# A change to a kernel

A Trainium2 kernel in Tile. Each change is traced through the code before it is run; then its result is given, and at the end why.

## The inputs

From the reference program:

~~~python
D_MODEL = 1024
BATCH = 1
SEQ = 512
DEPTH = 1
D_MIX = 2 * D_MODEL
N_GROUPS_MIX = 4
GROUP_W = D_MIX // N_GROUPS_MIX
HEAD_DIM = 64
Q_BLOCK = 128
EPS = 1e-6
NEG_INF = -1e30
TINY = 1e-30
FOX_HEADS = GROUP_W // HEAD_DIM
FOX_F_BIAS_INIT = 2.0
SSM_HEADS = GROUP_W // HEAD_DIM
SSM_STATE = 128
SSM_GROUPS = 2
SSM_CONV = 4
SSM_CHUNK = 128
SSM_CONV_DIM = GROUP_W + 2 * SSM_GROUPS * SSM_STATE
DT_MIN = 1e-3
DT_MAX = 1e-1
NSA_HEADS = GROUP_W // HEAD_DIM
NSA_KV_HEADS = 2
NSA_REP = NSA_HEADS // NSA_KV_HEADS
NSA_KV_W = NSA_KV_HEADS * HEAD_DIM
CMP_BLOCK = 32
CMP_STRIDE = 16
CMP_HIDDEN = 2 * HEAD_DIM
SEL_BLOCK = 64
SEL_TOPK = 16
WINDOW = 512
SEL_FORCE = 1e9
MEM_TOKENS = 256
MEM_HEADS = 4
MEM_HEAD_DIM = GROUP_W // MEM_HEADS
REL_BUCKETS = 32
REL_MAX_DIST = 128
FOX_COLS = 4 * GROUP_W + FOX_HEADS
SSM_COLS = GROUP_W + SSM_CONV_DIM + SSM_HEADS
NSA_COLS = 2 * GROUP_W + 6 * NSA_KV_W + 3 * NSA_HEADS
MEM_COLS = 2 * GROUP_W
_drawn_inputs = setup_inputs
def setup_inputs(seed: int = 0) -> dict:
    key = jax.random.key(seed)
    ks = jax.random.split(key, 20)
    f32 = jnp.float32
    def nrm(k, shape, scale):
        return scale * jax.random.normal(k, shape, f32)
    dt = jnp.exp(jax.random.uniform(ks[7], (DEPTH, SSM_HEADS), f32, math.log(DT_MIN), math.log(DT_MAX)))
    return {
        'x': nrm(ks[0], (BATCH, SEQ, D_MODEL), 1.0),
        'mem': nrm(ks[1], (BATCH, MEM_TOKENS, D_MODEL), 1.0),
        'norm_g': 1.0 + nrm(ks[2], (DEPTH, D_MODEL), 0.02),
        'w_in': nrm(ks[3], (DEPTH, D_MODEL, IN_COLS), D_MODEL ** -0.5),
        'fox_f_bias': FOX_F_BIAS_INIT + nrm(ks[4], (DEPTH, FOX_HEADS), 0.5),
        'ssm_conv_w': nrm(ks[5], (DEPTH, SSM_CONV, SSM_CONV_DIM), SSM_CONV ** -0.5),
        'ssm_conv_b': nrm(ks[6], (DEPTH, SSM_CONV_DIM), 0.02),
        'ssm_dt_bias': dt + jnp.log(-jnp.expm1(-dt)),
        'ssm_a_log': jnp.log(jax.random.uniform(ks[8], (DEPTH, SSM_HEADS), f32, 1.0, 16.0)),
        'ssm_d': 1.0 + nrm(ks[9], (DEPTH, SSM_HEADS), 0.1),
        'ssm_norm_g': 1.0 + nrm(ks[10], (DEPTH, GROUP_W), 0.02),
        'nsa_cmp_pe': nrm(ks[11], (DEPTH, 2, CMP_BLOCK, HEAD_DIM), 0.02),
        'nsa_cmp_w1': nrm(ks[12], (DEPTH, 2, CMP_BLOCK * HEAD_DIM, CMP_HIDDEN), (CMP_BLOCK * HEAD_DIM) ** -0.5),
        'nsa_cmp_w2': nrm(ks[13], (DEPTH, 2, CMP_HIDDEN, HEAD_DIM), CMP_HIDDEN ** -0.5),
        'rel_bias_table': nrm(ks[14], (REL_BUCKETS, NSA_HEADS), 0.5),
        'mem_norm_g': 1.0 + nrm(ks[15], (DEPTH, D_MODEL), 0.02),
        'w_mem_kv': nrm(ks[16], (DEPTH, D_MODEL, 2 * GROUP_W), D_MODEL ** -0.5),
        'w_out': nrm(ks[17], (DEPTH, D_MIX, D_MODEL), D_MIX ** -0.5),
        'final_norm_g': 1.0 + nrm(ks[18], (D_MODEL,), 0.02),
    }
def setup_inputs(seed=0):
    import zlib
    import numpy as np
    out = dict(_drawn_inputs(seed))
    spreads = {}
    factors = {'norm_g': 4.187,
     'ssm_conv_b': 30.344,
     'ssm_norm_g': 47.416,
     'nsa_cmp_pe': 37.022,
     'rel_bias_table': 3.498,
     'mem_norm_g': 8.0,
     'final_norm_g': 8.477,
     'ssm_d': 8.0}
    for name, (base, spread) in spreads.items():
        noise = np.random.default_rng([zlib.crc32(name.encode()), seed]).standard_normal(out[name].shape)
        drawn = base * np.exp(spread * noise) if base else spread * noise
        out[name] = __import__('jax').numpy.asarray(drawn.astype(out[name].dtype))
    for name, factor in factors.items():
        out[name] = (out[name] * factor).astype(out[name].dtype)
    return out
~~~

## The kernel

This version passes the check below. Parts that the changes do not touch are left out, as marked.

~~~python
import math
from contextlib import ExitStack
import numpy as np
import concourse.bass as bass
import concourse.tile as tile
from concourse import mybir
from concourse._compat import with_exitstack
FT = mybir.dt.float32
FR = mybir.dt.float32r
BF = mybir.dt.bfloat16
AF = mybir.ActivationFunctionType
OP = mybir.AluOpType
S, D, M = 512, 1024, 256
KT = D // 128
BIG = 1e30
EPS = 1e-6
BTW = 528
RVW = 656
# ... lines 19 to 24 stand in the diff
    + [("fq", 0), ("fk", 0), ("fq", 1), ("fk", 1), ("fg", 0), ("fq", 2), ("fk", 2), ("fg", 1),
       ("fq", 3), ("fk", 3), ("fg", 2), ("fg", 3)]
    + [("mk", 0), ("mq", 0), ("mk", 1), ("mq", 1), ("mk", 2), ("mg", 0), ("mk", 3)] + [("mv", i) for i in range(4)]
    + [("mq", 2), ("mg", 1), ("mq", 3), ("mg", 2), ("mg", 3)]
    + [("kc", 0), ("vc", 0), ("ks", 0), ("kw", 0), ("nq", 0)]
    + [("nq", 1), ("ng", 0), ("wo0", 0), ("wo0", 1), ("wo0", 2), ("wo0", 3), ("nq", 2),
       ("ng", 1), ("wo3", 0), ("wo3", 1), ("nq", 3), ("ng", 2)]
# ... lines 32 to 36 left out
class Sched:
    def __init__(self, ready):
# ... lines 39 to 41 left out
        self.clock = 0.0
        self.vec = 0.0
        self.spent = 0.0
    def add(self, key, gen):
        self.todo.append((key, gen))
    def fill(self, force=False):
        if not self.todo or not (force or self.ready(self.todo[0][0])):
            return False
        key, gen = self.todo[0]
        try:
            c = next(gen)
            self.clock += c
            self.spent += c
        except StopIteration:
            self.todo.pop(0)
            self.done.add(key)
        return True
    def need(self, key):
        while key not in self.done:
            self.fill(True)
    def wait(self, lat):
        t = self.clock + lat
# ... lines 64 to 69 stand in the diff
        return self.vec + lat
    def pipeline(self, steps, stages, depth, weight, quota):
        n = len(stages)
        at = [0] * n
        due = {}
        total = sum(weight(x) for x in steps)
        base, seen = self.spent, 0.0
        while at[-1] < len(steps):
            best = None
            for k in range(n - 1, -1, -1):
                i = at[k]
                if i >= len(steps) or (k and i >= at[k - 1]) or (k == 0 and i - at[-1] >= depth):
                    continue
                t = due.get((k, i), 0.0)
                if t <= self.clock:
                    best = (t, k, i)
                    break
                if best is None or t < best[0]:
                    best = (t, k, i)
            t, k, i = best
            if t > self.clock:
                if self.fill():
                    continue
                self.clock = t
            if k == 0:
                while self.spent - base < quota * seen / total and self.fill():
                    pass
                seen += weight(steps[i])
            r = stages[k](steps[i])
            due[k + 1, i] = self.ran(*r)
            at[k] += 1
@with_exitstack
# ... lines 102 to 108 stand in the diff
    ctx.enter_context(tc.manual_schedule())
    def G(name, dt=FT, w=512, p=128):
        return sb.tile([p, w], dt, name=name, tag="g", bufs=NG)
    def B4(name, shape, dt=FT):
        return sb.tile(shape, dt, name=name, tag="b4", bufs=8)
    def C1(name, shape, dt=FT):
        return sb.tile(shape, dt, name=name)
    def SM(name, w):
        return sb.tile([128, w], FT, name=name, tag="sm", bufs=20)
    def MD(name, w):
        return sb.tile([128, w], FT, name=name, tag="md", bufs=6)
    def PS(name):
        return ps.tile([128, 512], FT, name=name, tag="ps", bufs=8)
    raw, wh, wl, state = {}, {}, {}, {"load": 0, "split": 0, "next": 0}
    def load(n):
# ... lines 124 to 130 stand in the diff
            i = state["split"]
# ... lines 132 to 139 stand in the diff
        i = state["next"]
        assert ORDER[i] == key, (ORDER[i], key)
        state["next"] += 1
        split(i + 3)
        load(i + 5)
        return wh.pop(i), wl.pop(i)
    vec = C1("vec", [128, 120])
    nc.sync.dma_start(out=vec, in_=I["vec"])
    xt = [G(f"xt{k}") for k in range(KT)]
    for k in range(KT):
        nc.sync.dma_start(out=xt[k], in_=I["xT"][:, k, :])
        if k in (0, 2, 5):
            load({0: 1, 2: 2, 5: 3}[k])
    xn = [B4("xn", [128, D]) for t in range(4)]
    for t in range(4):
        nc.sync.dma_start(out=xn[t], in_=I["xn"][t])
    cst = C1("cst", [128, 788])
    nc.sync.dma_start(out=cst, in_=I["cst"])
    ident, U, cmask, ind = cst[:, 0:128], cst[:, 128:256], cst[:, 256:768], cst[:, 768:776]
    m4, cgi = cst[0:64, 776:780], cst[0:64, 780:788]
    v_ng, v_mg = vec[:, 0:8], vec[:, 8:16]
    v_cw, v_cb = vec[:, 16:48], vec[:, 48:56]
    v_d, v_sg = vec[:, 56:60], vec[:, 60:64]
    v_pe = vec[:, 64:96]
    v_fd, v_al = vec[:, 96:112], vec[:, 112:120]
    ones = C1("ones", [128, 128])
    V.memset(ones, 1.0)
    nhalf = C1("nhalf", [128, 8])
    V.memset(nhalf, -0.5)
    def rsq(src, n, scale, name, r=None):
        v = SM(name + "v", n)
        V.tensor_scalar(out=v, in0=src, scalar1=scale, scalar2=EPS, op0=OP.mult, op1=OP.add)
        r = SM(name + "r", n) if r is None else r
        P.tensor_tensor(out=r, in0=v, in1=nhalf[:, :n], op=OP.pow)
# ... lines 174 to 184 left out
    pw = PS("pw")
    for i in range(WARM):
        T.matmul(pw, warm[:, :128], warm, start=True, stop=True)
    s4f = G("s4")
    P.memset(s4f, 0.0)
    fv = [G(f"fv{t}") for t in range(4)]
    nv = C1("nv", [128, 4, 296])
    uh, ul, hh, hl = [], [], [], []
    for k in range(KT):
        uh.append(G("uh", FR))
        A.activation(uh[k], xt[k], AF.Copy, scale=v_ng[:, k:k + 1])
# ... lines 196 to 203 stand in the diff
        for t in range(4):
            A.activation(xn[t], xn[t], AF.Square, accum_out=ss[:, t:t + 1])
        rsq(ss, 4, 1.0 / D, "rx", rx)
    def proj_b(name, n, per, width):
        pb = [PS("pb") for t in range(4)]
        for i in range(n):
            h_, l_ = get((name, i))
# ... lines 211 to 213 left out
            for x, w_ in (("h", h_), ("l", l_)):
                if name == "bv" and i == 2 and x == "l":
                    norm_x()
                for k in ks_:
                    cs = slice((k - i * per) * width, (k - i * per + 1) * width)
                    for t in range(4):
                        tk = slice(t * 128, (t + 1) * 128)
# ... lines 221 to 226 left out
    def norm_x():
        pr = PS("pr")
        bcast_rows(pr, rx, 4)
        for k in range(KT + 2):
            if k < KT:
                V.scalar_tensor_tensor(out=xt[k], in0=xt[k], scalar=v_ng[:, k:k + 1], in1=pr, op0=OP.mult, op1=OP.mult)
                hh.append(G("hh", FR))
                A.activation(hh[k], xt[k], AF.Copy)
            if k > 1:
                hl.append(G("hl", FR))
                (P if k % 2 else V).tensor_tensor(out=hl[k - 2], in0=xt[k - 2], in1=hh[k - 2].bitcast(FT), op=OP.subtract)
    def scaled(t, out_, in_):
        if t % 2:
            A.activation(out_, in_, AF.Copy, scale=rx[:, t:t + 1])
# ... lines 241 to 246 left out
    for i in range(4):
        nc.sync.dma_start(out=mt[i].rearrange("p (k m) -> p k m", k=2), in_=I["memT"][:, 2 * i:2 * i + 2, :])
    mn = [B4("mn", [128, D]) for _ in range(2)]
    for t in range(2):
        nc.sync.dma_start(out=mn[t], in_=I["mn"][t])
# ... lines 252 to 255 left out
    def ready(key):
        return not key[0].startswith("wo") or (int(key[0][2]), 3) in o_hl
    bg = Sched(ready)
    R = {}
    def tile_a(key, sink, h=None, width=512):
        h_, l_ = get(key)
        p = PS("pj")
        hi, lo = h if h else (hh, hl)
        for k in range(KT):
            cs = slice(k * 128, (k + 1) * 128)
            three(p[:, :width], (h_[:, cs], l_[:, cs]), (hi[k], lo[k]), k == 0, k == KT - 1, width)
            yield 3 * 0.43 * width
        sink(p[:, :width], key)
    def s_split(scale, width=512):
        def sink(p, key):
            if width == 512:
                hi, lo = G("qh", FR), G("ql", FR)
            else:
                t = G("qh", FR)
                hi, lo = t[:, :width], t[:, width:2 * width]
            if scale == 1.0:
                A.copy(out=hi, in_=p)
                V.tensor_tensor(out=lo, in0=p, in1=hi.bitcast(FT), op=OP.subtract)
            else:
                A.activation(hi, p, AF.Copy, scale=scale)
                V.scalar_tensor_tensor(out=lo, in0=p, scalar=scale, in1=hi.bitcast(FT), op0=OP.mult, op1=OP.subtract)
# ... lines 282 to 287 stand in the diff
            x, y = slice(64 * a, 64 * a + 64), slice(64 - 64 * a, 128 - 64 * a)
            A.activation(L[a][x], p[x], AF.Copy, scale=-0.125)
        for a in range(2):
            x, y = slice(64 * a, 64 * a + 64), slice(64 - 64 * a, 128 - 64 * a)
            V.scalar_tensor_tensor(out=L[a][y], in0=p[x], scalar=-0.125, in1=L[a][x].bitcast(FT),
                                   op0=OP.mult, op1=OP.subtract)
    def split_k(p, Rs, lo, cs, scale):
        for a in range(2):
            x, y = slice(64 * a, 64 * a + 64), slice(64 - 64 * a, 128 - 64 * a)
            A.activation(Rs[a][x, cs], p[x], AF.Copy, scale=scale)
        for a in range(2):
            x, y = slice(64 * a, 64 * a + 64), slice(64 - 64 * a, 128 - 64 * a)
            V.scalar_tensor_tensor(out=lo[x, cs], in0=p[x], scalar=scale, in1=Rs[a][x, cs].bitcast(FT),
# ... lines 301 to 306 stand in the diff
    def qk(p, L, Rs, lo, a, qs, cs):
        hs = slice(64 * a, 64 * a + 64)
        T.matmul(p, L[a][:, qs], Rs[a][:, cs], start=True, stop=False)
        T.matmul(p, L[a][hs, qs], lo[hs, cs], start=False, stop=True)
    def s_fq(p, key):
        s_q(p, key)
        M = [G("M", FR) for _ in range(2)]
        for a in range(2):
            x, y = slice(64 * a, 64 * a + 64), slice(64 - 64 * a, 128 - 64 * a)
            h = 2 * key[1] + a
            A.activation(M[a][x], p[x], AF.Copy, scale=-0.125)
# ... lines 318 to 323 stand in the diff
            A.activation(Rs[a][x], p[x], AF.Copy)
            V.tensor_copy(out=lo[a][y], in_=cr[y].bitcast(FT))
        for a in range(2):
            x, y = slice(64 * a, 64 * a + 64), slice(64 - 64 * a, 128 - 64 * a)
            V.tensor_copy(out=Rs[a][y], in_=p[x])
# ... lines 329 to 334 stand in the diff
        R[key] = g
    def put_o(mixer, j, o):
        hi, lo = G("oh", FR), G("ol", FR)
        A.copy(out=hi, in_=o)
        P.tensor_tensor(out=lo, in0=o, in1=hi.bitcast(FT), op=OP.subtract)
        o_hl[mixer, j] = (hi, lo)
    acc = []
    def load_acc():
        for t in range(4):
            acc.append(sb.tile([128, D], FT, name="acc", tag="b4", bufs=8))
            nc.sync.dma_start(out=acc[t], in_=I["xn"][t])
    fin = {}
    def finish(t, cc):
        if not fin:
            fin["g"] = B4("fgn", [128, D])
            nc.sync.dma_start(out=fin["g"], in_=I["fng"])
            for u in range(4):
                fin[u] = SM("fs", 4)
        cs = slice(cc * 256, (cc + 1) * 256)
        a = acc[t]
        sq = G("sq", FT, 256)
        A.activation(sq, a[:, cs], AF.Square, accum_out=fin[t][:, cc:cc + 1])
        if cc < 3:
            P.tensor_tensor(out=a[:, cs], in0=a[:, cs], in1=fin["g"][:, cs], op=OP.mult)
        else:
            s1 = SM("s1", 1)
            V.tensor_reduce(out=s1, in_=fin[t], axis=mybir.AxisListType.X, op=OP.add)
            r = rsq(s1, 1, 1.0 / D, "rf")
# ... lines 363 to 365 left out
            A.activation(a[:, 512:1024], a[:, 512:1024], AF.Copy, scale=r)
            nc.sync.dma_start(out=out[t][:, 512:1024], in_=a[:, 512:1024])
    def out_proj(mixer, cc):
# ... lines 369 to 371 left out
        for t in range(4):
            p = PS("po")
            for f in range(4):
                hi, lo = o_hl[mixer, t if mixer == 1 else f]
                tk = slice(f * 128, (f + 1) * 128) if mixer == 1 else slice(t * 128, (t + 1) * 128)
                cs = slice(f * 256, (f + 1) * 256)
# ... lines 378 to 383 stand in the diff
    adders = {
        "fq": lambda k: tile_a(k, s_fq),
        "fk": lambda k: tile_a(k, s_fk),
        "fg": lambda k: tile_a(k, s_gate),
        "nq": lambda k: tile_a(k, s_q),
        "ng": lambda k: tile_a(k, s_gate),
        "z": lambda k: tile_a(k, s_gate),
        "mq": lambda k: tile_a(k, s_split(-(128 ** -0.5))),
        "mg": lambda k: tile_a(k, s_gate),
# ... lines 393 to 397 left out
    sp = C1("sp", [128, 4, 16])
    dA = C1("dA", [128, 32])
    gat = C1("gat", [128, 4, 24])
    def smalls():
        y = SM("y", 64).rearrange("p (t c) -> p t c", t=4)
        V.tensor_tensor(out=y, in0=nv[:, :, 256:272], in1=v_fd[:, None, :].to_broadcast([128, 4, 16]), op=OP.add)
        V.tensor_scalar(out=y[:, :, 0:8], in0=y[:, :, 0:8], scalar1=-1.0, scalar2=None, op0=OP.mult)
        e = SM("e", 64).rearrange("p (t c) -> p t c", t=4)
        V.scalar_tensor_tensor(out=e, in0=y, scalar=-1.0, in1=y, op0=OP.mult, op1=OP.max)
        A.activation(e, e, AF.Exp, scale=-1.0)
        z = SM("z", 64).rearrange("p (t c) -> p t c", t=4)
        V.tensor_scalar(out=z, in0=e, scalar1=2.0, scalar2=None, op0=OP.add)
        V.reciprocal(z, z)
        V.tensor_tensor(out=z, in0=z, in1=e, op=OP.mult)
        z2 = SM("z2", 64).rearrange("p (t c) -> p t c", t=4)
        V.tensor_tensor(out=z2, in0=z, in1=z, op=OP.mult)
        V.tensor_scalar(out=e, in0=z2, scalar1=1.0 / 17, scalar2=None, op0=OP.mult)
        for n in (15, 13, 11, 9, 7, 5, 3):
            V.scalar_tensor_tensor(out=e, in0=e, scalar=1.0 / n, in1=z2, op0=OP.add, op1=OP.mult)
        V.scalar_tensor_tensor(out=e, in0=e, scalar=1.0, in1=z, op0=OP.add, op1=OP.mult)
        V.tensor_scalar(out=y, in0=y, scalar1=0.0, scalar2=None, op0=OP.max)
        V.scalar_tensor_tensor(out=sp, in0=e, scalar=2.0, in1=y, op0=OP.mult, op1=OP.add)
# ... lines 420 to 423 left out
        V.scalar_tensor_tensor(out=dA.rearrange("p (t h) -> p t h", t=4), in0=sp[:, :, 8:16], scalar=-1.0,
                               in1=ea[:, None, :].to_broadcast([128, 4, 8]), op0=OP.mult, op1=OP.mult)
        A.activation(gat, nv[:, :, 272:296], AF.Tanh, scale=0.5)
        V.tensor_scalar(out=gat, in0=gat, scalar1=1.0, scalar2=0.5, op0=OP.add, op1=OP.mult)
    def fox_bias():
        s4 = s4f.rearrange("p (t c) -> p t c", t=4)
        p = PS("pd")
        for t in range(4):
            for u in range(t + 1):
                T.matmul(p[:, t * 128:(t + 1) * 128], s4[:, u, :], U if u == t else ones, start=u == 0, stop=u == t)
        cr = G("cr", FR)
        A.activation(cr, p, AF.Copy, scale=-1.0)
        for r in (slice(32, 64), slice(96, 128)):
            V.scalar_tensor_tensor(out=cr[r], in0=p[r], scalar=-1.0, in1=cr[r].bitcast(FT),
                                   op0=OP.mult, op1=OP.subtract)
        return cr
    def softmax_neg(p, w, mask, nm, sm_, name):
        t = G(name, FT, w) if w > 64 else SM(name, w)
        V.tensor_tensor_reduce(out=t, in0=p, in1=mask, scale=1.0, scalar=BIG / 10, op0=OP.add, op1=OP.min, accum_out=nm)
        A.activation(t, t, AF.Exp, scale=-1.0, bias=nm, accum_out=sm_)
# ... lines 444 to 451 left out
    def transposes(blocks, pts):
        i = 0
        while i < len(blocks):
            n = min(4, len(blocks) - i)
            p = PS("pT")
            for k in range(n):
                T.transpose(p[:, k * 128:(k + 1) * 128], blocks[i + k], ident)
            pt = G("pt", FT, n * 128)
# ... lines 460 to 463 left out
    def fox():
        st = {}
        def s1(s):
            j, b = s
            if b == 0:
                bg.need(("fk", j))
            if b >= 2 and j < 3:
                bg.need((("fq", "fk")[b - 2], j + 1))
            L, Ms = R["fq", j]
            Rs, lo = R["fk", j]
            w = (b + 1) * 128
            qs = slice(b * 128, (b + 1) * 128)
            nm, sm_ = SM("nm", 2), SM("sm", 2)
            pr = []
            for a in range(2):
                p = PS("pS")
                T.matmul(p[:, :w], L[a][:, qs], Rs[a][:, :w], start=True, stop=False)
                T.matmul(p[:, :w], Ms[a][:, qs], lo[a][:, :w], start=False, stop=True)
                pr.append(softmax_neg(p[:, :w], w, cmask[:, 512 - w:], nm[:, a:a + 1], sm_[:, a:a + 1], "pF"))
            rs = SM("rs", 2)
            V.reciprocal(rs, sm_)
# ... lines 485 to 498 stand in the diff
            if b == 0:
                st["o"] = PS("pO")
            o = st["o"]
            for k in range(b + 1):
                for a in range(2):
                    T.matmul(o[64 * a:64 * a + 64, b * 128:(b + 1) * 128],
# ... lines 505 to 511 stand in the diff
            if b == 3:
                bg.need(("fg", j))
                of = G("of")
                V.scalar_tensor_tensor(out=of, in0=o, scalar=0.5, in1=R.pop(("fg", j)), op0=OP.mult, op1=OP.mult)
# ... lines 516 to 522 stand in the diff
    oneh = B4("oneh", [33, RVW])
    nc.sync.dma_start(out=oneh, in_=I["onehot"])
    tb = C1("tb", [33, 8])
    nc.sync.dma_start(out=tb[0:32], in_=I["rel"])
    V.memset(tb[32:33], -BIG)
    w2 = C1("w2", [128, 2, 64])
    nc.sync.dma_start(out=w2, in_=I["w2"])
    w1 = []
    def load_w1():
        for j in range(2):
            w1.append([B4("w1", [128, 8, 128]) for _ in range(2)])
            for h in range(2):
                nc.sync.dma_start(out=w1[j][h], in_=I["w1"][j, :, h * 8:(h + 1) * 8, :])
    def rel_bias():
        sbv = G("rvs", FT, 512), G("rvt", FT, 512)
        for i in range(2):
            p = PS("prv")
            cs = slice(i * 328, (i + 1) * 328)
            T.matmul(p[:8, :328], tb, oneh[:, cs], start=True, stop=True)
            A.activation(sbv[i][:8, :328], p[:8, :328], AF.Copy, scale=-1.0)
# ... lines 543 to 546 left out
                nc.sync.dma_start(out=rows[j][a], in_=bass.AP(tensor=src.tensor, offset=src.offset,
                                                              ap=[[0, 128], [1, RVW]]))
            yield 0
    def bias_tile(j):
        t = B4("bt", [128, 2, BTW])
        for a in range(2):
            src = rows[j][a]
# ... lines 554 to 564 stand in the diff
        x = B4("xst", [128, 2, 512])
        V.tensor_copy(out=x[0:64, 0, :], in_=t[0:64])
        V.tensor_copy(out=x[64:128, 1, 0:511], in_=t[64:128, 1:512])
        nc.sync.dma_start(out=x[64:128, 0, 0:511], in_=t[0:64, 1:512])
        nc.sync.dma_start(out=x[0:64, 1, :], in_=t[64:128, :])
        xst[key[0]] = x
    def compress():
# ... lines 572 to 578 stand in the diff
            x = xst.pop(nm)
            xp.append(B4("xp", [128, 16, 64]))
            P.memset(xp[j][:, :, 62:64], 0.0)
            for c2 in range(2):
                for g in range(2):
                    P.tensor_tensor(
                        out=xp[j][:, c2 * 8:(c2 + 1) * 8, g * 31:(g + 1) * 31],
# ... lines 586 to 588 left out
        bg.wait(7000)
        p = PS("pcm")
# ... lines 591 to 596 left out
        V.scalar_tensor_tensor(out=th, in0=th, scalar=1.0, in1=p[:, :128], op0=OP.add, op1=OP.mult)
        bg.clock += 4400
        bg.wait(2500)
        p = PS("pct")
        T.transpose(p[:, :128], th, ident)
        tt = MD("tt", 128)
        V.tensor_copy(out=tt, in_=p[:, :128])
        bg.wait(2000)
        ps_ = [tt[:, 0:62], tt[:, 64:126]]
# ... lines 606 to 612 stand in the diff
        A.activation(vcm[0:31], q[:31, :128], AF.Copy, scale=0.5)
    def nsa():
        st, bts = {}, {}
        def s1(s):
            j, b, a = s
            if b == 0 and a == 0:
                bg.need(("nq", j))
                if j == 0:
                    bg.need(("kw", 0))
                    bg.need(("nq", 0))
                    bts[0] = bias_tile(0)
                if j < 3:
                    bts[j + 1] = bias_tile(j + 1)
            if b == 2 and j < 3:
                bg.need(("nq", j + 1))
            bt = bts[j]
            L = R["nq", j]
            Rw, low = R["kw", 0]
            w = (b + 1) * 128
# ... lines 632 to 649 stand in the diff
            tw = softmax_neg(p2[:, :w], w, bt[:, a, 512 - w:512], nm[:, 2:3], sm_[:, 2:3], "pN")
            V.tensor_scalar(out=rs, in0=sm_, scalar1=1e-30, scalar2=None, op0=OP.max)
            V.reciprocal(rs, rs)
            gc = a * 4 + j
            V.tensor_tensor(out=rs, in0=rs, in1=gat[:, b, gc:gc + 17:8], op=OP.mult)
            pcp = SM("pcp", 32)
            V.memset(pcp, 0.0) if nc_ < 32 else None
            V.tensor_scalar(out=pcp[:, :nc_], in0=tc_, scalar1=rs[:, 0:1], scalar2=None, op0=OP.mult)
# ... lines 658 to 664 stand in the diff
            pts = []
            blocks = [t[:, k * 128:(k + 1) * 128] for t in (ts, tw) for k in range(b + 1)]
            transposes(blocks, pts)
            p = PS("pT")
            T.transpose(p[:32, :128], pcp, ident)
# ... lines 670 to 676 stand in the diff
                return 0, 0, 0
            if b == 0:
                st["o"] = PS("pO")
            o = st["o"]
            pa = [st.pop((j, b, x)) for x in range(2)]
            os_ = [o[64 * x:64 * x + 64, b * 128:(b + 1) * 128] for x in range(2)]
            for x in range(2):
                T.matmul(os_[x], vcm[:, x * 64:(x + 1) * 64], pa[x][1][:32], start=True, stop=False)
            for br in range(2):
                for k in range(b + 1):
                    for x in range(2):
# ... lines 688 to 694 stand in the diff
                return 0, 0, 0
            o = st.pop(("e", s))
            if b == 3:
                bg.need(("ng", j))
                of = G("of")
                V.scalar_tensor_tensor(out=of, in0=o, scalar=0.5, in1=R.pop(("ng", j)), op0=OP.mult, op1=OP.mult)
# ... lines 701 to 710 stand in the diff
        V.memset(cb[:, 0:3], 0.0)
        A.copy(out=cb[:, 3:515], in_=p)
        A.activation(y, p, AF.Identity, scale=cwh[:, i * 4 + 3:i * 4 + 4], bias=cbh[:, i:i + 1])
        for k in range(3):
            V.scalar_tensor_tensor(out=y, in0=cb[:, k:k + 512], scalar=cwh[:, i * 4 + k:i * 4 + k + 1], in1=y,
                                   op0=OP.mult, op1=OP.add)
        th = G("th")
        A.activation(th, y, AF.Tanh)
        V.scalar_tensor_tensor(out=y, in0=th, scalar=1.0, in1=y, op0=OP.add, op1=OP.mult)
        xs[i] = y
    cwh = C1("cwh", [128, 32])
    V.tensor_scalar(out=cwh, in0=v_cw, scalar1=0.5, scalar2=None, op0=OP.mult)
    cbh = C1("cbh", [128, 8])
    V.tensor_scalar(out=cbh, in0=v_cb, scalar1=0.5, scalar2=None, op0=OP.mult)
    umask = C1("umask", [128, 128])
    V.tensor_scalar(out=umask, in0=U, scalar1=BIG, scalar2=-BIG, op0=OP.mult, op1=OP.add)
    def ssm_pre():
        pa = PS("pa")
        T.matmul(pa[:, 0:32], U, dA, start=True, stop=True)
        T.matmul(pa[:, 32:64], ones, dA, start=True, stop=True)
        nacs, dte, decR = (C1(n, [128, 32]) for n in ("nacs", "dte", "decR"))
        V.tensor_scalar(out=nacs, in0=pa[:, 0:32], scalar1=-1.0, scalar2=None, op0=OP.mult)
        V.tensor_tensor(out=dte, in0=pa[:, 32:64], in1=nacs, op=OP.add)
# ... lines 734 to 736 left out
        V.tensor_copy(out=dA2[:, 0:32], in_=dA)
        V.tensor_copy(out=dA2[:, 32:64], in_=dA)
        bg.wait(1000)
        pa = PS("pa")
        T.matmul(pa[:64, :128], dA2, U, start=True, stop=True)
        ar = sb.tile([64, 128], FR, name="ar", tag="md", bufs=6)
        A.copy(out=ar, in_=pa[:64, :128])
        V.tensor_tensor(out=ar[32:64], in0=pa[32:64, :128], in1=ar[32:64].bitcast(FT), op=OP.subtract)
        bd = G("bd", FR)
        V.tensor_tensor(out=bd[:64].rearrange("p (i l) -> p i l", i=4),
                        in0=ar.bitcast(FT)[:, None, :].to_broadcast([64, 4, 128]),
                        in1=m4[:, :, None].to_broadcast([64, 4, 128]), op=OP.mult)
        cgs = B4("cgs", [64, 8, 128], FR)
        V.tensor_copy(out=cgs, in_=cgi[:, :, None].to_broadcast([64, 8, 128]))
        return nacs, dte, decR, bd, cgs
    def ssm():
        bg.need(("z", 3))
# ... lines 754 to 756 left out
        V.tensor_copy(out=dtv.rearrange("p (t h) -> p t h", t=4), in_=sp[:, :, 8:16])
        prev = None
        st = {}
        def s1(c):
            ck = slice(c * 128, (c + 1) * 128)
            prs = []
            for g in range(2):
                pr = PS("pR")
                T.matmul(pr, cgs[:, c * 2 + g, :], bd[:64], start=True, stop=True)
                prs.append(pr)
            pg = PS("pG")
            for g in range(2):
                T.matmul(pg[:, g * 128:(g + 1) * 128], xs[4 + g][:, ck], xs[6 + g][:, ck], start=True, stop=True)
            pt = PS("pX")
            for j in range(4):
                T.transpose(pt[:, j * 128:(j + 1) * 128], xs[j][:, ck], ident)
            if c < 3:
                pb_ = PS("pB")
# ... lines 775 to 791 left out
            if c < 3:
                bt = G("bt", FT, 256)
                A.copy(out=bt, in_=pb_[:, :256])
                xde = G("xde")
                P.tensor_tensor(out=xde.rearrange("p (h d) -> p h d", h=8),
                                in0=xdt.rearrange("p (h d) -> p h d", h=8), in1=hb(dte, c), op=OP.mult)
            for g in range(2):
                m = mt[g]
                for i in range(4):
                    h = c * 8 + g * 4 + i
                    A.activation(m[:, i * 128:(i + 1) * 128], m[:, i * 128:(i + 1) * 128], AF.Exp, bias=nacs[:, h:h + 1])
                mv = m.rearrange("p (h l) -> p h l", h=4)
                V.tensor_tensor(out=mv, in0=mv, in1=pg[:, None, g * 128:(g + 1) * 128].to_broadcast([128, 4, 128]),
                                op=OP.mult)
                if c:
# ... lines 807 to 813 stand in the diff
            old = prev
            if c < 3:
                pst = PS("pst")
                for g in range(2):
                    T.matmul(pst[:, g * 256:(g + 1) * 256], bt[:, g * 128:(g + 1) * 128], xde[:, g * 256:(g + 1) * 256],
                             start=True, stop=True)
                new = G("prev")
                if c == 0:
                    V.tensor_copy(out=new, in_=pst)
                else:
                    nvw = new.rearrange("p (h d) -> p h d", h=8)
                    V.tensor_tensor(out=nvw, in0=prev.rearrange("p (h d) -> p h d", h=8), in1=hb(decR, c), op=OP.mult)
# ... lines 826 to 832 stand in the diff
            po = PS("pY")
            for j in range(4):
                for a in range(2):
                    h = 2 * j + a
                    T.matmul(po[64 * a:64 * a + 64, j * 128:(j + 1) * 128], xdt[:, h * 64:(h + 1) * 64],
                             mt[j // 2][:, (h % 4) * 128:(h % 4 + 1) * 128], start=True, stop=c == 0)
# ... lines 839 to 845 left out
            for j in range(4):
                jc = slice(j * 128, (j + 1) * 128)
                V.scalar_tensor_tensor(out=yc[:, jc], in0=xs[j][:, ck], scalar=v_d[:, j:j + 1], in1=po[:, jc],
                                       op0=OP.mult, op1=OP.add)
            for j in range(4):
                jc = slice(j * 128, (j + 1) * 128)
                V.scalar_tensor_tensor(out=yc[:, jc], in0=yc[:, jc], scalar=0.5, in1=R["z", j][:, ck],
                                       op0=OP.mult, op1=OP.mult)
            A.activation(sq, yc, AF.Square)
            for g in range(2):
                P.tensor_tensor(out=sq[:, g * 256:g * 256 + 128], in0=sq[:, g * 256:g * 256 + 128],
                                in1=sq[:, g * 256 + 128:g * 256 + 256], op=OP.add)
# ... lines 858 to 871 stand in the diff
            bcast_rows(pr, r, 2)
            of, hi, lo = G("of"), G("oh", FR), G("ol", FR)
            V.tensor_tensor(out=of.rearrange("p (g j l) -> p g j l", g=2, j=2),
                            in0=yc.rearrange("p (g j l) -> p g j l", g=2, j=2),
                            in1=pr[:, :256].rearrange("p (g l) -> p g l", g=2)[:, :, None, :].to_broadcast([128, 2, 2, 128]),
                            op=OP.mult)
            A.copy(out=hi, in_=of)
# ... lines 879 to 885 stand in the diff
    mh, ml = [], []
    def mem_r():
        ms = SM("ms", 2)
        for t in range(2):
            A.activation(mn[t], mn[t], AF.Square, accum_out=ms[:, t:t + 1])
        return rsq(ms, 2, 1.0 / D, "rm")
    def prep_mem(r):
        pr = PS("prm")
        bcast_rows(pr, r, 2)
        for i in range(4):
            hi, lo = G("mh", FR), G("ml", FR)
            for k in range(2):
                cs = slice(k * 256, (k + 1) * 256)
# ... lines 899 to 901 left out
            P.tensor_tensor(out=lo, in0=mt[i], in1=hi.bitcast(FT), op=OP.subtract)
            for k in range(2):
                mh.append(hi[:, k * 256:(k + 1) * 256])
                ml.append(lo[:, k * 256:(k + 1) * 256])
            yield 0
    def mem_v():
        p = [PS("pmv") for _ in range(2)]
        mvt = [G("mv") for _ in range(2)]
        for i in range(4):
            h_, l_ = get(("mv", i))
            for k2 in range(2):
                k = 2 * i + k2
                cs = slice(k2 * 512, (k2 + 1) * 512)
                for t in range(2):
                    tk = slice(t * 128, (t + 1) * 128)
# ... lines 917 to 920 left out
        R["mv"] = mvt
    def mem():
        st = {}
        def s1(s):
            j, b2 = s
            bg.need(("mq", min(j + b2, 3)))
            qh, ql = R["mq", j]
            kh, kl = R["mk", j]
            p = PS("pS")
            for i in range(2):
                qs = slice((2 * b2 + i) * 128, (2 * b2 + i + 1) * 128)
                three(p[:, i * 256:(i + 1) * 256], (qh[:, qs], ql[:, qs]), (kh, kl), True, True, 0)
            nm, sm_, rs = SM("nm", 2), SM("sm", 2), SM("rs", 2)
            V.tensor_reduce(out=nm, in_=p.rearrange("p (i m) -> p i m", i=2), axis=mybir.AxisListType.X, op=OP.min)
            t = G("pM")
            for i in range(2):
                cs = slice(i * 256, (i + 1) * 256)
                A.activation(t[:, cs], p[:, cs], AF.Exp, scale=-1.0, bias=nm[:, i:i + 1], accum_out=sm_[:, i:i + 1])
            V.reciprocal(rs, sm_)
            for i in range(2):
# ... lines 941 to 947 stand in the diff
            for k in range(2):
                for i in range(2):
                    T.transpose(p[:, (k * 2 + i) * 128:(k * 2 + i + 1) * 128],
                                t[:, i * 256 + k * 128:i * 256 + (k + 1) * 128], ident)
# ... lines 952 to 958 stand in the diff
            if b2 == 0:
                st["o"] = PS("pO")
            o = st["o"]
            for k in range(2):
# ... lines 963 to 969 stand in the diff
            if b2 == 1:
                bg.need(("mg", j))
                of = G("of")
                V.scalar_tensor_tensor(out=of, in0=o, scalar=0.5, in1=R.pop(("mg", j)), op0=OP.mult, op1=OP.mult)
# ... lines 974 to 985 stand in the diff
    adders.update(extra)
    seen_mv = False
    for key in ORDER[7:]:
        if key[0] == "mv":
            if not seen_mv:
                bg.add(("mv", 0), mem_v())
                seen_mv = True
            continue
        if key == ("fg", 2):
            bg.add(("memx", 0), prep_mem(rm))
        if key == ("fg", 2):
            bg.add(("rel", 0), rel_bias())
        bg.add(key, adders[key[0]](key))
    bg.need(("fq", 0))
    bg.wait(1500)
    cr = fox_bias()
    bg.need(("fk", 0))
    bg.wait(5000)
# ... lines 1004 to 1008 left out
    bg.need(("nq", 1))
    nsa()
    ssm()
    while bg.todo:
        bg.fill(True)
# ... lines 1014 to 1018 left out
def _layout(a):
# ... lines 1020 to 1036 left out
    wst = np.zeros((len(ORDER), 128, 1024), w.dtype)
    for i, (k, j) in enumerate(ORDER):
        if k == "bv":
            wst[i] = bv[2 * j:2 * j + 2].transpose(1, 0, 2).reshape(128, 1024)
        elif k == "bc":
            wst[i, :, :888] = bc[3 * j:3 * j + 3].transpose(1, 0, 2).reshape(128, 888)
        elif k == "mv":
            wst[i] = mv[2 * j:2 * j + 2].transpose(1, 0, 2).reshape(128, 1024)
        elif k == "mk":
            wst[i] = ta(wm, r(0, j))
        elif k[:2] == "wo":
            m = wo[rows[int(k[2])]].reshape(4, 128, 1024)[:, :, 256 * j:256 * (j + 1)]
            wst[i] = m.transpose(1, 0, 2).reshape(128, 1024)
        else:
            cols = {"fq": lambda: r(FOX, j), "fk": lambda: r(FOX + 512, j), "fg": lambda: r(FOX + 1536, j),
# ... lines 1052 to 1055 left out
                    "ks": lambda: r(NSA + 768, 0), "kw": lambda: r(NSA + 1024, 0),
                    "mq": lambda: r(MEM, j), "mg": lambda: r(MEM + 512, j)}[k]()
            wst[i] = ta(w, cols)
# ... lines 1059 to 1063 left out
    vec = np.concatenate([
# ... lines 1065 to 1082 left out
    return {
        "wst": wst,
# ... lines 1085 to 1088 left out
        "cst": cst, "vec": c(vec), "onehot": oneh, "rel": c(f["rel_bias_table"]),
# ... lines 1090 to 1093 left out
def build(nc, arrays, dbg=None):
    I = {n: nc.dram_tensor("in_" + n, v.shape, mybir.dt.from_np(v.dtype), kind="ExternalInput").ap()
         for n, v in arrays.items()}
    out = nc.dram_tensor("out_0", (4, 128, 1024), FT, kind="ExternalOutput").ap()
    with tile.TileContext(nc) as tc:
        block_kernel(tc, I, out, dbg)
# ... lines 1100 to 1107 left out
~~~

## The check

Each version is built for the chip and then run in the instruction-level simulator with its race detector on. The run must end, and the outputs must be finite and agree with the reference within bounds. A version can fail by a data race, a semaphore race, a deadlock, NaN or inf, wrong values, a read of memory that it has not written, or a refusal by the build. The simulator fills memory that was never written with NaN and refuses most reads of bytes that still belong to an earlier tile. Tile gives a tile its slot at its first write; tiles of one tag take their slots in the order in which the code first writes them, while other ready work may be reordered; a deadlock over slots is found when the kernel is built. The race detector takes semaphore waits and drains, with what follows from them, as order. Queue order serves between TensorE's matmuls and transposes, except in the row-tile case below; on another engine it does not order a compute instruction's write after an earlier compute instruction's read, whatever the distance. It also counts as data races, when nothing orders them, two engines on one PSUM bank and 32-partition quadrant, reads included; two matmuls from different row tiles of one tiling mode into one bank and quadrant; and two Pool instructions in which different Q7 cores both read or both write the same 16 partitions, the cores being counted from each operand's start partition. A wait on an engine's compute instruction covers its earlier compute instructions. Most reads of SBUF or PSUM bytes last written under another tensor's name are refused, padding included.

## Change 1, to the kernel above

~~~diff
--- before.py
+++ after.py
@@ -19,6 +19,12 @@
 LAST = 1
 WARM = 14
 QF, QM, QN, QS = 70e3, 50e3, 130e3, 8e3
+DF, DM, DN, DS = 5, 4, 5, 3
+F1, F2, F3 = 2000, 1500, 600
+N1, N2, N3 = 2500, 2000, 600
+M1, M2, M3 = 3000, 1500, 600
+S1, S2, S3, S4 = 2500, 1500, 2500, 2000
+VQ, VK, VG, VC, VO = 1300, 3000, 700, 2600, 350
 FOX, SSM, NSA, MEM = 0, 2056, 3600, 5416
 ORDER = (
     [("bv", i) for i in range(4)] + [("bc", i) for i in range(3)]
@@ -64,6 +70,8 @@
         while self.clock < t:
             if not self.fill():
                 self.clock = t
+    def load(self, cost):
+        self.vec = max(self.vec, self.clock) + cost
     def ran(self, pe, vec, lat):
         self.clock += pe
         self.vec = max(self.vec, self.clock) + vec
@@ -102,7 +110,7 @@
 def block_kernel(ctx, tc, I, out, dbg=None):
     nc = tc.nc
     V, A, P, T = nc.vector, nc.scalar, nc.gpsimd, nc.tensor
-    NG = 50
+    NG = 49
     sb = ctx.enter_context(tc.tile_pool(name="sb", bufs=1))
     ps = ctx.enter_context(tc.tile_pool(name="ps", bufs=8, space=bass.MemoryType.PSUM))
     dr = ctx.enter_context(tc.tile_pool(name="dr", bufs=1, space=bass.MemoryType.DRAM))
@@ -124,7 +132,11 @@
         while state["load"] < min(n, len(ORDER)):
             i = state["load"]
             raw[i] = sb.tile([128, 1024], FT, name="raw", bufs=3)
-            nc.sync.dma_start(out=raw[i], in_=I["wst"][i])
+            if i == 0:
+                for h in range(2):
+                    nc.sync.dma_start(out=raw[i][:, h * 512:(h + 1) * 512], in_=I["wst"][i, :, h * 512:(h + 1) * 512])
+            else:
+                nc.sync.dma_start(out=raw[i], in_=I["wst"][i])
             state["load"] += 1
     def split(n):
         while state["split"] < min(n, len(ORDER)):
@@ -132,8 +144,9 @@
             load(i + 1)
             wh[i] = sb.tile([128, 1024], FR, name="wh", bufs=4)
             wl[i] = sb.tile([128, 1024], FR, name="wl", bufs=4)
-            A.activation(wh[i], raw[i], AF.Copy)
-            P.tensor_tensor(out=wl[i], in0=raw[i], in1=wh[i].bitcast(FT), op=OP.subtract)
+            for h in ((slice(0, 512), slice(512, 1024)) if i == 0 else (slice(0, 1024),)):
+                A.activation(wh[i][:, h], raw[i][:, h], AF.Copy)
+                P.tensor_tensor(out=wl[i][:, h], in0=raw[i][:, h], in1=wh[i].bitcast(FT)[:, h], op=OP.subtract)
             del raw[i]
             state["split"] += 1
     def get(key):
@@ -196,8 +209,8 @@
         ul.append(G("ul", FR))
         V.scalar_tensor_tensor(out=ul[k], in0=xt[k], scalar=v_ng[:, k:k + 1], in1=uh[k].bitcast(FT),
                                op0=OP.mult, op1=OP.subtract)
-        if k % 2:
-            split(min(k // 2 + 1, 2))
+        if k in (0, 3):
+            split(1 if k == 0 else 2)
     rx = C1("rx", [128, 4])
     def stat_x():
         ss = SM("ss", 4)
@@ -282,6 +295,7 @@
             R[key] = (hi, lo)
         return sink
     def s_q(p, key):
+        bg.load(VQ)
         L = [G("L", FR) for _ in range(2)]
         R[key] = L
         for a in range(2):
@@ -301,6 +315,7 @@
                                    op0=OP.mult, op1=OP.subtract)
             V.tensor_scalar(out=Rs[a][y, cs], in0=p[x], scalar1=scale, scalar2=None, op0=OP.mult)
     def s_k(p, key):
+        bg.load(VK)
         Rs, lo = [G("Rk", FR) for _ in range(2)], G("Rl", FR)
         split_k(p, Rs, lo, slice(0, 512), 1.0)
         R[key] = (Rs, lo)
@@ -318,6 +333,7 @@
             A.activation(M[a][y], ind[y, h:h + 1].to_broadcast([64, 512]), AF.Copy)
         R[key] = (R[key], M)
     def s_fk(p, key):
+        bg.load(VK)
         Rs, lo = [G("Rk", FR) for _ in range(2)], [G("Rl", FR) for _ in range(2)]
         for a in range(2):
             x, y = slice(64 * a, 64 * a + 64), slice(64 - 64 * a, 128 - 64 * a)
@@ -329,6 +345,7 @@
             V.tensor_tensor(out=lo[a][x], in0=p[x], in1=Rs[a][x].bitcast(FT), op=OP.subtract)
         R[key] = (Rs, lo)
     def s_gate(p, key):
+        bg.load(VG)
         g = G("sg")
         A.activation(g, p, AF.Tanh, scale=0.5)
         V.scalar_tensor_tensor(out=g, in0=g, scalar=1.0, in1=p, op0=OP.add, op1=OP.mult)
@@ -378,6 +395,7 @@
                 three(p[:, :256], (hi[:, tk], lo[:, tk]), (h_[:, cs], l_[:, cs]), f == 0, f == 3, 256)
                 yield 3 * 107
             a = acc[t][:, cc * 256:(cc + 1) * 256]
+            bg.load(VO)
             V.tensor_tensor(out=a, in0=a, in1=p[:, :256], op=OP.add)
             if mixer == LAST:
                 finish(t, cc)
@@ -485,14 +503,14 @@
             for a in range(2):
                 V.tensor_scalar(out=pr[a], in0=pr[a], scalar1=rs[:, a:a + 1], scalar2=None, op0=OP.mult)
             st[s] = pr
-            return 4 * max(107, 0.42 * w), 4.0 * w + 250, 1.4 * w + 2000
+            return 4 * max(107, 0.42 * w), 4.0 * w + 250, 1.4 * w + F1
         def s2(s):
             j, b = s
             pr = st[s]
             pts = []
             transposes([pr[a][:, k * 128:(k + 1) * 128] for a in range(2) for k in range(b + 1)], pts)
             st[s] = pts
-            return 218 * (b + 1), 300 * (b + 1), 1500
+            return 218 * (b + 1), 300 * (b + 1), F2
         def s3(s):
             j, b = s
             pts = st.pop(s)
@@ -505,7 +523,7 @@
                              fv[k][:, (2 * j + a) * 64:(2 * j + a + 1) * 64], pts[a * (b + 1) + k],
                              start=k == 0, stop=k == b)
             st["e", s] = o
-            return 274 * (b + 1), 0, 600
+            return 274 * (b + 1), 0, F3
         def s4(s):
             j, b = s
             o = st.pop(("e", s))
@@ -516,7 +534,7 @@
                 put_o(0, j, of)
                 del R["fq", j], R["fk", j]
             return 0, 0, 0
-        bg.pipeline([(j, b) for j in range(4) for b in range(4)], [s1, s2, s3, s4], 5,
+        bg.pipeline([(j, b) for j in range(4) for b in range(4)], [s1, s2, s3, s4], DF,
                     lambda s: s[1] + 2, QF)
     rv = dr.tile([8, RVW], FT, name="rv")
     rows = [[dr.tile([128, RVW], FT, name=f"rows{j}_{a}") for a in range(2)] for j in range(4)]
@@ -554,11 +572,17 @@
             nc.sync.dma_start(out=t[:, a, :], in_=bass.AP(tensor=src.tensor, offset=src.offset + 127,
                                                           ap=[[RVW - 1, 128], [1, BTW]]))
         return t
-    kcx = [C1("kx0", [128, 544], FR), C1("kx1", [128, 544], FR)], C1("kxl", [128, 544], FR)
+    kcx = [C1("kx0", [128, 672], FR), C1("kx1", [128, 672], FR)], C1("kxl", [128, 672], FR)
     vcm = C1("vcm", [32, 128])
     def s_ks(p, key):
-        split_k(p, kcx[0], kcx[1], slice(32, 544), 1.0)
+        bg.load(VK)
+        split_k(p, kcx[0], kcx[1], slice(160, 672), 1.0)
     xst = {}
+    def s_kw(p, key):
+        s_k(p, key)
+        Rs, lo = R[key]
+        for d, x in zip((kcx[0][0], kcx[0][1], kcx[1]), (Rs[0], Rs[1], lo)):
+            V.tensor_copy(out=d[:, 0:128], in_=x[:, 0:128].bitcast(FT))
     def s_kv(p, key):
         t = G("kv")
         A.copy(out=t, in_=p)
@@ -572,7 +596,7 @@
         bg.need(("kc", 0))
         bg.need(("vc", 0))
         for x in (kcx[0][0], kcx[0][1], kcx[1]):
-            V.memset(x[:, 0:32].bitcast(FT), 0.0)
+            V.memset(x[:, 128:160].bitcast(FT), 0.0)
         V.memset(vcm, 0.0)
         xp = []
         for j, nm in ((0, "kc"), (1, "vc")):
@@ -606,7 +630,7 @@
         q = PS("pcq")
         for g in range(2):
             T.matmul(q[64 * g:64 * g + 64, :31], w2[:, 0, :], ps_[0][:, g * 31:(g + 1) * 31], start=True, stop=True)
-        split_k(q[:, :31], kcx[0], kcx[1], slice(0, 31), 0.5)
+        split_k(q[:, :31], kcx[0], kcx[1], slice(128, 159), 0.5)
         q = PS("pcq")
         for g in range(2):
             T.matmul(q[:31, g * 64:(g + 1) * 64], ps_[1][:, g * 31:(g + 1) * 31], w2[:, 1, :], start=True, stop=True)
@@ -632,18 +656,22 @@
             nc_ = 8 * (b + 1)
             qs = slice(b * 128, (b + 1) * 128)
             nm, sm_, rs = SM("nm", 3), SM("sm", 3), SM("rs", 3)
-            if b < 3:
+            if b == 0:
                 p = PS("pS")
-                qk(p[:, :32 + w], L, kcx[0], kcx[1], a, qs, slice(0, 32 + w))
-                pc, p1 = p[:, :nc_], p[:, 32:32 + w]
+                qk(p[:, :288], L, kcx[0], kcx[1], a, qs, slice(0, 288))
+                p2, pc, p1 = p[:, :128], p[:, 128:128 + nc_], p[:, 160:288]
             else:
-                p = PS("pC")
-                qk(p[:, :32], L, kcx[0], kcx[1], a, qs, slice(0, 32))
-                p1 = PS("pS")
-                qk(p1, L, kcx[0], kcx[1], a, qs, slice(32, 544))
-                pc = p[:, :nc_]
-            p2 = PS("pW")
-            qk(p2[:, :w], L, Rw, low, a, qs, slice(0, w))
+                p = PS("pS")
+                if b < 3:
+                    qk(p[:, :32 + w], L, kcx[0], kcx[1], a, qs, slice(128, 160 + w))
+                    pc, p1 = p[:, :nc_], p[:, 32:32 + w]
+                else:
+                    qk(p[:, :32], L, kcx[0], kcx[1], a, qs, slice(128, 160))
+                    p1 = PS("pS")
+                    qk(p1, L, kcx[0], kcx[1], a, qs, slice(160, 672))
+                    pc = p[:, :nc_]
+                p2 = PS("pW")
+                qk(p2[:, :w], L, Rw, low, a, qs, slice(0, w))
             cb = 415 - 128 * b
             tc_ = softmax_neg(pc, nc_, bt[:, a, cb:cb + 16 * (nc_ - 1) + 1:16], nm[:, 0:1], sm_[:, 0:1], "pN")
             ts = softmax_neg(p1, w, bt[:, a, 512 - w:512], nm[:, 1:2], sm_[:, 1:2], "pN")
@@ -658,7 +686,7 @@
             V.tensor_scalar(out=ts, in0=ts, scalar1=rs[:, 1:2], scalar2=None, op0=OP.mult)
             V.tensor_scalar(out=tw, in0=tw, scalar1=rs[:, 2:3], scalar2=None, op0=OP.mult)
             st[s] = (pcp, ts, tw)
-            return 4 * max(107, 0.42 * w) + (214 if b == 3 else 30), 4.0 * w + 700, 1.4 * w + 2500
+            return 4 * max(107 if b else 60, 0.42 * w) + (214 if b == 3 else 30), 4.0 * w + 700, 1.4 * w + N1
         def s2(s):
             j, b, a = s
             pcp, ts, tw = st[s]
@@ -670,7 +698,7 @@
             ct = MD("ct", 128)
             evac(ct[:32], p[:32, :128])
             st[s] = (pts, ct)
-            return 218 * (b + 1) + 109, 300 * (b + 1), 2000
+            return 218 * (b + 1) + 109, 300 * (b + 1), N2
         def s3(s):
             j, b, a = s
             if a == 0:
@@ -688,7 +716,7 @@
                         T.matmul(os_[x], nv[:, k, br * 128 + x * 64:br * 128 + x * 64 + 64], pa[x][0][br * (b + 1) + k],
                                  start=False, stop=br == 1 and k == b)
             st["e", s] = o
-            return 548 * (b + 1) + 274, 0, 600
+            return 548 * (b + 1) + 274, 0, N3
         def s4(s):
             j, b, a = s
             if a == 0:
@@ -701,10 +729,11 @@
                 put_o(2, j, of)
                 del R["nq", j]
             return 0, 0, 0
-        bg.pipeline([(j, b, a) for j in range(4) for b in range(4) for a in range(2)], [s1, s2, s3, s4], 5,
+        bg.pipeline([(j, b, a) for j in range(4) for b in range(4) for a in range(2)], [s1, s2, s3, s4], DN,
                     lambda s: s[1] + 2, QN)
     xs = {}
     def s_conv(p, key):
+        bg.load(VC)
         i = key[1]
         cb = sb.tile([128, 516], FT, name="cb", bufs=2)
         y = G("xs")
@@ -807,7 +836,7 @@
                     ev = ce[g].rearrange("p (h l) -> p h l", h=4)
                     P.tensor_tensor(out=ev, in0=ev, in1=xs[6 + g][:, None, ck].to_broadcast([128, 4, 128]), op=OP.mult)
             st[c] = (xdt, mt, ce, bt, xde)
-            return 1800, 3200, 2500
+            return 1800, 3200, S1
         def s2(c):
             nonlocal prev
             xdt, mt, ce, bt, xde = st[c]
@@ -826,7 +855,7 @@
                     V.tensor_tensor(out=new, in0=new, in1=pst, op=OP.add)
                 prev = new
             st[c] = (xdt, mt, ce, old)
-            return 860, 1200, 1500
+            return 860, 1200, S2
         def s3(c):
             ck = slice(c * 128, (c + 1) * 128)
             xdt, mt, ce, old = st.pop(c)
@@ -858,14 +887,14 @@
             P.tensor_tensor(out=yc.rearrange("p (j l) -> p j l", j=4), in0=yc.rearrange("p (j l) -> p j l", j=4),
                             in1=v_sg[:, :, None].to_broadcast([128, 4, 128]), op=OP.mult)
             st[c] = (yc, sq)
-            return 2200, 2200, 2500
+            return 2200, 2200, S3
         def s4(c):
             yc, sq = st[c]
             pn = PS("pn")
             for g in range(2):
                 T.matmul(pn[:, g:g + 1], sq[:, g * 256:g * 256 + 128], ones[:, 0:1], start=True, stop=True)
             st[c] = (yc, rsq(pn[:, 0:2], 2, 1.0 / 256, "rs"))
-            return 430, 70, 2000
+            return 430, 70, S4
         def s5(c):
             yc, r = st.pop(c)
             pr = PS("prs")
@@ -879,7 +908,7 @@
             P.tensor_tensor(out=lo, in0=of, in1=hi.bitcast(FT), op=OP.subtract)
             o_hl[1, c] = (hi, lo)
             return 440, 600, 0
-        bg.pipeline(list(range(4)), [s1, s2, s3, s4, s5], 3, lambda s: 1, QS)
+        bg.pipeline(list(range(4)), [s1, s2, s3, s4, s5], DS, lambda s: 1, QS)
         for j in range(4):
             del R["z", j]
         xs.clear()
@@ -941,7 +970,7 @@
                 cs = slice(i * 256, (i + 1) * 256)
                 V.tensor_scalar(out=t[:, cs], in0=t[:, cs], scalar1=rs[:, i:i + 1], scalar2=None, op0=OP.mult)
             st[s] = t
-            return 660, 1400, 3000
+            return 660, 1400, M1
         def s2(s):
             t = st[s]
             p = PS("pT")
@@ -952,7 +981,7 @@
             pt = G("pt")
             evac(pt, p)
             st[s] = pt
-            return 440, 300, 1500
+            return 440, 300, M2
         def s3(s):
             j, b2 = s
             pt = st.pop(s)
@@ -963,7 +992,7 @@
                 T.matmul(o[:, b2 * 256:(b2 + 1) * 256], R["mv"][k][:, j * 128:(j + 1) * 128],
                          pt[:, k * 256:(k + 1) * 256], start=k == 0, stop=k == 1)
             st["e", s] = o
-            return 860, 0, 600
+            return 860, 0, M3
         def s4(s):
             j, b2 = s
             o = st.pop(("e", s))
@@ -974,12 +1003,12 @@
                 put_o(3, j, of)
                 del R["mq", j], R["mk", j]
             return 0, 0, 0
-        bg.pipeline([(j, b) for j in range(4) for b in range(2)], [s1, s2, s3, s4], 4, lambda s: 1, QM)
+        bg.pipeline([(j, b) for j in range(4) for b in range(2)], [s1, s2, s3, s4], DM, lambda s: 1, QM)
     smalls()
     rm = mem_r()
     extra = {
         "kc": lambda k: tile_a(k, s_kv), "vc": lambda k: tile_a(k, s_kv),
-        "ks": lambda k: tile_a(k, s_ks), "kw": lambda k: tile_a(k, s_k),
+        "ks": lambda k: tile_a(k, s_ks), "kw": lambda k: tile_a(k, s_kw),
         "xb": lambda k: tile_a(k, s_conv),
         "mk": lambda k: tile_a(k, s_split(1.0, 256), (mh, ml), 256),
     }
~~~

### Trace

1. The hunks in order.
- Constants: `DF..DS`, `F1..S4` and `VQ..VO` are new module names.
- `Sched.load` is new and raises `self.vec`.
- `NG` goes 50 to 49 (tag "g", [128,512] fp32 slots).
- `load`: stage 0 of `raw` arrives by two half DMAs.
- `split`: stage 0 of `wh`/`wl` is done in two halves.
- The `uh`/`ul` loop calls `split` at k = 0 and 3, formerly 1, 3, 5, 7.
- `bg.load(...)` is added in `s_q`, `s_k`, `s_fk`, `s_gate`, `s_ks`, `s_conv` and `out_proj`.
- Return latencies and depths become names.
- `kcx` goes 544 to 672 columns. `s_ks` writes 160:672, `compress` clears 128:160 and writes 128:159, and the new `s_kw` copies into 0:128.
- `nsa.s1`: b == 0 uses one PSUM tile of 288 columns; b > 0 has shifted slices.
- `extra["kw"]` now points to `s_kw`.

2. Are the renamed numbers equal to the old ones? Fox returned 2000, 1500, 600 and now returns F1, F2, F3 = 2000, 1500, 600. Mem 3000, 1500, 600 equals M1..M3. NSA 2500, 2000, 600 equals N1..N3. SSM 2500, 1500, 2500, 2000 equals S1..S4. Depths 5, 4, 5, 3 match the old literals. No printed local hides these names: `s_fq` binds `M`, not `M1`, and the stage functions are lower case. Only the estimate of `s1` at b == 0 changes, `107 if b else 60`.

3. Space. Three `kcx` tensors grow by 128 × 4 = 512 bytes each, so +1536 bytes per partition. One "g" slot leaves, −2048. The net is −512 bytes, and no other tile grows, so the fit that held before still holds.

4. Stage 0 halves. Trip i = 0: the DMAs fill `raw[0]` columns 0:512 and 512:1024. The loop over `h` then has ScalarE write `wh[0][:, h]` and Pool write `wl[0][:, h]` from `raw[0]` and `wh[0]`. Together the halves cover 0:1024, so no column of `wl[0]` stays unwritten. Both Pool operations start at partition 0, so each core keeps its own 16 partitions. Every SBUF operand is same-start and fp32 wide. For i = 1 the tuple has the single slice 0:1024, as before.

5. Does the moved `split` disturb the rings? At k = 0, `split(1)` runs i = 0; `load(1)` finds state "load" already 3 after the xt loop. At k = 3, `split(2)` runs i = 1; `load(2)` is satisfied too. The first `get` then calls `split(3)`, making `wh` 0, 1, 2 of four slots, and `load(5)` with 0, 1, 2 already consumed, leaving raw 3 and 4 of three slots. `uh` of k = 0 precedes the first split, and ScalarE's work does not depend on a later instruction. No cycle forms here.

6. Column map of `kcx`. 0:128 holds window keys 0..127, 128:160 compressed keys, 160:672 all selected keys. `split_k(q[:, :31], ..., slice(128, 159), 0.5)` has 31 columns, matching `q[:, :31]`. Column 159 is cleared by `V.memset(x[:, 128:160].bitcast(FT), 0.0)`, over all three tensors and all partitions. `slice(160, 672)` has 512 columns, matching `p`.

7. Is 0:128 written on every partition before it is read? `s_k` makes `Rs` and `lo`. `split_k` fills Rs[a][x] on ScalarE and Rs[a][y] on VectorE, and `lo[x]` for a = 0 and a = 1, hence all 128 partitions. `zip((kcx[0][0], kcx[0][1], kcx[1]), (Rs[0], Rs[1], lo))` pairs like with like. The copy is SBUF to SBUF, input seen as fp32 and output FR; the values do not change, since `Rs` and `lo` were already written as FR. The Trainium skill warns that VectorE's drain does not make a same-engine read-after-write safe; here Tile tracks the tile accesses and generates the semaphores, so the copies after the VectorE writes are ordered.

8. Is `kw` finished before `nsa.s1` reads? For j = 0, b = 0, a = 0, `bg.need(("kw", 0))` drives the generator past its sink, and `todo` is taken from its head, so `ks` is done too. The compressed columns come from `compress`, whose call lies in left-out lines; nothing in the diff moves it. The columns of memset, ks and kw are disjoint, so their mutual order does not matter.

9. `s1` by hand.
- b = 0: w = 128, nc_ = 8. `qk(p[:, :288], ..., slice(0, 288))`; p2 = 0:128, pc = 128:136, p1 = 160:288. These are window, compressed and selected, in agreement with step 6.
- b = 2: w = 384, slice(128, 544) is 416 columns = 32 + w; pc = 0:24, p1 = 32:416.
- b = 3: slice(128, 160) into p, slice(160, 672) into p1, `p2` from `Rw`.
- Largest output is 512 fp32, one bank, as the Trainium skill's PSUM page requires.

10. PSUM hazards at b = 0. The single tile is opened by the full-K matmul with start=True and closed by the half-K one over the same 288 columns, so nothing reopens the bank. The three `softmax_neg` calls read it by VectorE only; ScalarE works on SBUF `t`. Each such read has one PSUM tensor input, `p`, and an SBUF mask. One bank fewer is wanted at b == 0 than before, so pressure on the 8 "ps" slots falls there.

11. Does the b = 0 mask still fit the window? `bt[:, a, 512 - w:512]` is [128,128] and serves ts and tw as before; the window keys for query block 0 are keys 0..127, exactly the copied ones. R["kw", 0] remains for b > 0.

12. The open place: one slot fewer in tag "g" while `bg.load` alters emission. `load` raises `vec`, `ran` returns `self.vec + lat`, so `due` moves later and `if self.fill(): continue` can pull more projections forward. Those sinks allocate "g" tiles: L 2, M 2, Rs 2, lo 2 for a fox pair, one per gate. Could a 50th live tile arise whose release is emitted later? At `norm_x`, xt 8 + uh 8 + ul 8 + hh 8 + hl 8 + s4f 1 = 41; `fv` adds at most 4, giving 45, below 49, and each xt is freed by an already emitted subtraction.

13. In the fox phase: hh/hl 16, fv 4, cr 1, two pairs 16 make 37, plus gates, pF pairs and pt tiles. That gets near 49 if the background runs well ahead. Bounds: `ready` only holds back "wo" keys; the rest may run whenever a wait occurs, once they reach the head of `todo`. A larger `vec` also makes foreground stages later, while `bg.need` calls are unchanged. The tail of `ORDER` and the lifetimes of mt are in left-out lines, so no peak can be formed exactly. A deadlock over slots stays possible but no printed line leads to one.

14. Are the `bg.load` calls safe otherwise? `bg` exists before any sink runs, `self.vec` is set in `__init__`, and the method emits no instruction. In `out_proj` it stands between taking the slice `a` and the add, which is unaffected.

15. Weighing. Widths, columns, coverage and PSUM use agree throughout. The riskiest new access is the 0:288 read of `kcx` at b = 0, closed by `bg.need(("kw", 0))` with the three copies in `s_kw`. The remaining risk is a build-time slot deadlock in tag "g" from 49 slots and a shifted order, which is uncertain. The forecast is a pass.

Verdict before the run: it passes the check (chance of passing: 70 in 100).

### Result

The version deadlocked.

~~~text
DeadlockException: Deadlock detected!
Tile pt_1345 (needed by I-1346, InstTensorCopy from kernel.py::467) is waiting for a slot of tag 'g' of pool 'sb' (bufs=49); all of that tag's slots are held by L_1168, L_1169, L_911, L_912, M_1174, M_1175, M_917, M_918, Rk_1023, Rk_1024, Rk_1249, Rk_1250, Rl_1025, Rl_1026, Rl_1251, Rl_1252, fv0_123, fv1_124, fv2_125, fv3_126, hh_273, hh_276, hh_279, hh_284, hh_289, hh_294, hh_299, hh_304, hl_281, hl_286, hl_291, hl_296, hl_301, hl_306, hl_308, hl_310, mh_1264, mh_1270, mh_1276, mh_1282, ml_1265, ml_1271, ml_1277, ml_1283, oh_1074, ol_1075, pF_1321, pF_1327, sg_1100.
Tile raw_1477 (needed by I-1478, InstDMACopy from kernel.py::139) is waiting for a slot of tag 'raw' (without tag= or offset=, a tile's tag is its name) of pool 'sb' (bufs=3); all of that tag's slots are held by raw_1184, raw_1310, raw_1409.
If the tiles on a line above must be live at the same time, raise bufs= for their tag or give some of them another tag.
  line 1134, in kernel: build(nc, arrays)
  line 1127, in build: with tile.TileContext(nc) as tc:
~~~

## Trying a fix

The "g" line counts 49 holders: 16 in two fox query-key sets, 4 `fv`, 16 `hh`/`hl`, 8 `mh`/`ml`, `oh` and `ol`, 2 `pF`, 1 `sg`. `pt_1345` is the fiftieth. The `pF` pair frees only after its transposes and the `pt` copies that empty their PSUM, so nothing can leave first. `NG = 49` set this off; the `raw` line is likely the stalled prefetch behind it. Once the next `oh`, `ol` and gate arrive, 50 may not suffice either. A repair must supply several slots without more SBUF. `get` calls `split(i + 3)`, so only stages i, i+1 and i+2 of `wh` and `wl` need coexist; stage i-1's matmuls are already emitted. Dropping each fourth buffer yields 8192 bytes, four slots of 2048.

~~~diff
--- before.py
+++ after.py
@@ -111,5 +111,5 @@
     nc = tc.nc
     V, A, P, T = nc.vector, nc.scalar, nc.gpsimd, nc.tensor
-    NG = 49
+    NG = 53
     sb = ctx.enter_context(tc.tile_pool(name="sb", bufs=1))
     ps = ctx.enter_context(tc.tile_pool(name="ps", bufs=8, space=bass.MemoryType.PSUM))
@@ -143,6 +143,6 @@
             i = state["split"]
             load(i + 1)
-            wh[i] = sb.tile([128, 1024], FR, name="wh", bufs=4)
-            wl[i] = sb.tile([128, 1024], FR, name="wl", bufs=4)
+            wh[i] = sb.tile([128, 1024], FR, name="wh", bufs=3)
+            wl[i] = sb.tile([128, 1024], FR, name="wl", bufs=3)
             for h in ((slice(0, 512), slice(512, 1024)) if i == 0 else (slice(0, 1024),)):
                 A.activation(wh[i][:, h], raw[i][:, h], AF.Copy)
~~~

The SBUF total equals the failing version's: 8192 bytes leave `wh` and `wl`, and 8192 enter "g". Stage i+2 waits for stage i-1's matmuls, which precede it in the code, so three buffers should close no cycle. With 53 slots, 48 long-lived tiles, a gate, a `pF` pair and two `pt` tiles still fit. Left-out allocations, a later peak, or a fault hidden behind this build error remain the risks. A pass is likely. Chance of passing: 80 in 100.

The patched version passed the check.

The run confirms that 53 "g" slots suffice with three `wh` and three `wl` buffers; the patched version was not run on a chip. It cures the fault for the check and gives up the fourth weight buffer's prefetch. "must supply several slots" is too strong: the message shows one lacking. That stage i-1's matmuls precede `get` rests partly on left-out lines of `proj_b`, `mem_v` and `out_proj`. That the `pF` pair waits for the `pt` copies is inferred. A tile's release waits for its own accessors, which for `pF` end with the transposes, and the message does not show what kept those back.

## Why change 1 failed

The rule comes from the message: tiles of one tag that must live together need that many `bufs`, or some of them another tag. `fill` creates the tiles of the projections and of `prep_mem` ahead of the foreground, so their lifetimes overlap with those of `fox`. Before the change there were one more "g" slot and no `bg.load` raising `self.vec`, and that version built. It is not shown that `NG = 49` without `bg.load` would have deadlocked.

On a chip. The build stops while the instructions are being ordered, so no program exists and nothing reaches a chip.

The trace in hindsight. Step 13 went wrong. It counted "hh/hl 16, fv 4, cr 1, two pairs 16 make 37", then "plus gates, pF pairs and pt tiles", and closed with "no printed line leads to one". It left out `hi, lo = G("mh", FR), G("ml", FR)` in `prep_mem`, four trips and so 8 slots, and the `oh`/`ol` pair of `put_o`.

The printed queue loop puts `prep_mem(rm)` in front of `("fg", 2)`, after `("fk", 3)`, and `ready` holds back only "wo" keys, so it may run inside `fox`.

Left-out lines were given as the reason no peak could be formed, yet these allocations are printed. Step 12 counted only the `norm_x` phase, which was not the peak. Step 3's count of bytes is right, but it does not say whether the remaining slots suffice. Step 15 named the right risk and ranked it below a pass. The patched version keeps the wider `kcx` and `bg.load` and takes the space from `wh` and `wl`.

To carry over. When a change takes a slot from a shared tag or lets background work run further ahead, list every tile of that tag, of the foreground and of the background generators, that may be live at once, queue order included, and compare the sum with `bufs`.
